# A change to a kernel

A Trainium2 kernel in Tile. Each change is traced through the code before it is run; then its result is given, and at the end why.

## The inputs

From the reference program:

~~~python
D_MODEL = 2048
BATCH = 1
SEQ = 1024
DEPTH = 1
D_MIX = D_MODEL
POOL_WIDTH = D_MIX // 2
SSM_WIDTH = D_MIX - POOL_WIDTH
POOL_WINDOWS = (2, 4, 8, 16)
N_POOL_GROUPS = len(POOL_WINDOWS)
POOL_GROUP = POOL_WIDTH // N_POOL_GROUPS
SSM_GROUP = 16
N_SSM_GROUPS = SSM_WIDTH // SSM_GROUP
SSM_STATE = 64
PLE_DIM = 256
EPS = 1e-6
DT_MIN = 1e-3
DT_MAX = 1e-1
A_RE_MAX = -1e-4
kernel_name = "hybrid_pool_s5_parallel_heads"
_drawn_inputs = setup_inputs
def setup_inputs(seed: int = 0) -> dict:
    key = jax.random.key(seed)
    ks = jax.random.split(key, 20)
    f32 = jnp.float32
    n = lambda k, shape, s: jax.random.normal(k, shape, f32) * s
    x = jax.random.normal(ks[0], (BATCH, SEQ, D_MODEL), f32)
    p = jax.random.normal(ks[1], (DEPTH, BATCH, SEQ, PLE_DIM), f32)
    norm_gain = 1.0 + n(ks[2], (DEPTH, D_MODEL), 0.02)
    w_in = n(ks[3], (DEPTH, D_MODEL, 2 * D_MIX), D_MODEL ** -0.5)
    w_pool = n(ks[4], (DEPTH, N_POOL_GROUPS, POOL_GROUP, POOL_GROUP), POOL_GROUP ** -0.5)
    pool_scale = 1.0 + n(ks[5], (DEPTH, POOL_WIDTH), 0.02)
    a_re = -0.5 + n(ks[6], (DEPTH, N_SSM_GROUPS, SSM_STATE), 0.01)
    a_im = (math.pi * jnp.arange(SSM_STATE, dtype=f32))[None, None, :] + n(
        ks[7], (DEPTH, N_SSM_GROUPS, SSM_STATE), 0.01)
    log_dt = jax.random.uniform(ks[8], (DEPTH, N_SSM_GROUPS), f32,
                                math.log(DT_MIN), math.log(DT_MAX))
    b_scale = (2.0 * SSM_GROUP) ** -0.5
    b_re = n(ks[9], (DEPTH, N_SSM_GROUPS, SSM_STATE, SSM_GROUP), b_scale)
    b_im = n(ks[10], (DEPTH, N_SSM_GROUPS, SSM_STATE, SSM_GROUP), b_scale)
    c_scale = SSM_STATE ** -0.5
    c_re = n(ks[11], (DEPTH, N_SSM_GROUPS, SSM_GROUP, SSM_STATE), c_scale)
    c_im = n(ks[12], (DEPTH, N_SSM_GROUPS, SSM_GROUP, SSM_STATE), c_scale)
    d_skip = n(ks[13], (DEPTH, SSM_WIDTH), 1.0)
    w_glu = n(ks[14], (DEPTH, SSM_WIDTH, 2 * SSM_WIDTH), SSM_WIDTH ** -0.5)
    w_out = n(ks[15], (DEPTH, D_MIX, D_MODEL), D_MIX ** -0.5)
    w_ple = n(ks[16], (DEPTH, PLE_DIM, D_MODEL), PLE_DIM ** -0.5)
    w_ple_gate = n(ks[17], (DEPTH, D_MODEL, D_MODEL), D_MODEL ** -0.5)
    final_gain = 1.0 + n(ks[18], (D_MODEL,), 0.02)
    return {"x": x, "p": p, "norm_gain": norm_gain, "w_in": w_in, "w_pool": w_pool,
            "pool_scale": pool_scale, "a_re": a_re, "a_im": a_im, "log_dt": log_dt,
            "b_re": b_re, "b_im": b_im, "c_re": c_re, "c_im": c_im, "d_skip": d_skip,
            "w_glu": w_glu, "w_out": w_out, "w_ple": w_ple, "w_ple_gate": w_ple_gate,
            "final_gain": final_gain}
def setup_inputs(seed=0):
    import zlib
    import numpy as np
    out = dict(_drawn_inputs(seed))
    spreads = {}
    factors = {'norm_gain': 5.666,
     'pool_scale': 22.026,
     'a_re': 64.0,
     'a_im': 41.92,
     'log_dt': 42.184,
     'b_re': 58.896,
     'b_im': 58.88,
     'c_re': 59.28,
     'c_im': 58.264,
     'final_gain': 8.054,
     'p': 7.946,
     'w_ple': 7.938,
     'w_ple_gate': 8.0}
    for name, (base, spread) in spreads.items():
        noise = np.random.default_rng([zlib.crc32(name.encode()), seed]).standard_normal(out[name].shape)
        drawn = base * np.exp(spread * noise) if base else spread * noise
        out[name] = __import__('jax').numpy.asarray(drawn.astype(out[name].dtype))
    for name, factor in factors.items():
        out[name] = (out[name] * factor).astype(out[name].dtype)
    return out
~~~

## The kernel

This version passes the check below. Parts that the changes do not touch are left out, as marked.

~~~python
from contextlib import ExitStack
import concourse.bass as bass
import concourse.tile as tile
from concourse import mybir
from concourse._compat import with_exitstack
from concourse.masks import make_identity
F32 = mybir.dt.float32
F32R = mybir.dt.float32r
I32 = mybir.dt.int32
AF = mybir.ActivationFunctionType
ALU = mybir.AluOpType
PSUM = bass.MemoryType.PSUM
DRAM = bass.MemoryType.DRAM
P = 128
L = 1024
HT = 512
D = 2048
KD = D // P
W = 1024
KW = W // P
G = 64
N = 64
C = 16
T = 8
NC = L // T
EPS = 1e-6
A_RE_MAX = -1e-4
MAGIC = 12582912.0
@with_exitstack
def hybrid_trunk(ctx: ExitStack, tc: tile.TileContext, x, p, norm_gain, w_in, w_pool, pool_scale,
                 a_re, a_im, log_dt, b_re, b_im, c_re, c_im, d_skip, w_glu, w_out, w_ple,
                 w_ple_gate, final_gain, out):
    nc = tc.nc
    sp = nc.sync
    dve = nc.vector
    act = nc.scalar
    pool = nc.gpsimd
    pe = nc.tensor
    x = x[0]
    p = p[0, 0]
    out = out[0]
    w_in = w_in[0].rearrange("(k p) c -> p k c", p=P)
    w_pool = w_pool[0]
    w_glu = w_glu[0].rearrange("(k p) c -> p k c", p=P)
    w_out = w_out[0].rearrange("(k p) c -> p k c", p=P)
    w_ple = w_ple[0].rearrange("(k p) c -> p k c", p=P)
    w_ple_gate = w_ple_gate[0].rearrange("(k p) c -> p k c", p=P)
    cst = ctx.enter_context(tc.tile_pool(name="cst", bufs=1))
    s_p = ctx.enter_context(tc.tile_pool(name="s_p", bufs=32))
    q_p = ctx.enter_context(tc.tile_pool(name="q_p", bufs=2))
    r_p = ctx.enter_context(tc.tile_pool(name="r_p", bufs=3))
    w_p = ctx.enter_context(tc.tile_pool(name="w_p", bufs=5))
    st_p = ctx.enter_context(tc.tile_pool(name="st_p", bufs=12))
    mm_p = ctx.enter_context(tc.tile_pool(name="mm_p", bufs=4, space=PSUM))
    aux_p = ctx.enter_context(tc.tile_pool(name="aux_p", bufs=4, space=PSUM))
    dr = ctx.enter_context(tc.tile_pool(name="dr", bufs=1, space=DRAM))
    ctx.enter_context(tc.manual_schedule())
    xT_d = dr.tile([D, L], F32, name="xT_d")
    u_d = dr.tile([W, T, NC], F32, name="u_d")
    g_d = dr.tile([W, T, NC], F32, name="g_d")
    sg_d = dr.tile([W, L], F32, name="sg_d")
    pg_d = dr.tile([W, L], F32, name="pg_d")
    ya_d = dr.tile([W, L], F32, name="ya_d")
    h_d = dr.tile([D, L], F32, name="h_d")
    B_d = dr.tile([P, G, P], F32, name="B_d")
    L_d = dr.tile([P, G, P], F32, name="L_d")
    K_d = dr.tile([G * C * P + P], F32, name="K_d")
    def st(dt=F32, shape=(P, HT), name="st"):
        return st_p.tile(list(shape), dt, tag="st", name=name)
    def slot(name):
        return s_p.tile([P, 2, HT], F32R, tag="S", name=name)
    def aux(name="aux"):
        return aux_p.tile([P, HT], F32, tag="aux", name=name)
    def f(ap):
        return ap.bitcast(F32)
    def tt(eng, o, a, b, op):
        eng.tensor_tensor(out=o, in0=a, in1=b, op=op)
    def ts(eng, o, a, s1, op0, s2=None, op1=None):
        if op1 is None:
            eng.tensor_scalar(out=o, in0=a, scalar1=s1, scalar2=None, op0=op0)
        else:
            eng.tensor_scalar(out=o, in0=a, scalar1=s1, scalar2=s2, op0=op0, op1=op1)
    def stt(o, a, s, b, op0, op1):
        dve.scalar_tensor_tensor(out=o, in0=a, scalar=s, in1=b, op0=op0, op1=op1)
    par = st(name="par")[0:40, 0:P]
    sp.dma_start(out=par[0:16], in_=norm_gain[0].rearrange("(k p) -> k p", p=P))
    sp.dma_start(out=par[16:32], in_=final_gain.rearrange("(k p) -> k p", p=P))
    sp.dma_start(out=par[32:40], in_=pool_scale[0].rearrange("(k p) -> k p", p=P))
    ident = cst.tile([P, P], F32, name="ident")
    make_identity(nc, ident)
    ones = cst.tile([P, P], F32, name="ones")
    dve.memset(ones, 1.0)
    inv = cst.tile([P, 16], F32, name="inv")
    for i in range(16):
        pool.memset(inv[:, i:i + 1], 1.0 / (i + 1))
    sgn = cst.tile([P, 2], F32, name="sgn")
# ... lines 97 to 100 left out
    mhalf = cst.tile([P, 4], F32, name="mhalf")
    pool.memset(mhalf, -0.5)
    AR = cst.tile([P, 64], F32, name="AR")
    AI = cst.tile([P, 64], F32, name="AI")
    AR2 = cst.tile([P, 64], F32, name="AR2")
    AI2 = cst.tile([P, 64], F32, name="AI2")
    tA = cst.tile([P, 64], F32, name="tA")
    tB = cst.tile([P, 64], F32, name="tB")
    dT = cst.tile([16, G], F32, name="dT")
    parT = cst.tile([P, 40], F32, name="parT")
    mask = cst.tile([P, T], F32, name="mask")
    mk = st(name="mk")[0:T, 0:P]
    pool.memset(mk, 0.0)
    for i in range(T):
        pool.memset(mk.rearrange("p (c i) -> p c i", i=T)[0:T - i, :, i], 1.0)
    rstd = cst.tile([P, L], F32, tag="rs", name="rstd")
    ssq = cst.tile([P, 2, 4, 8], F32, name="ssq")
    rs4 = cst.tile([P, 2, 4], F32, name="rs4")
    chunks = []
    steps = []
    def chunk(ap, nk):
        chunks.append({"ap": ap, "nk": nk, "raw": None, "last": None})
        return len(chunks) - 1
    def step(ch, kk, mats, pre=(), post=()):
        chunks[ch]["last"] = len(steps)
        n = sum(1 for _ in mats)
        steps.append({"ch": ch, "kk": kk, "mats": mats, "pre": list(pre), "post": list(post),
                      "w": None, "dur": 1.28 * n})
        return steps[-1]
    acts = {}
    banks = {}
    bg = []
    clock = [0.0, 0.0]
    late = []
    def store(o, i, n=1):
        late.append([n, o, i])
    def emit_stores(every=False):
        for e in list(late):
            e[0] -= 1
            if e[0] < 0 or every:
                late.remove(e)
                sp.dma_start(out=e[1], in_=e[2])
    def load(c):
        ch = chunks[c]
        ch["raw"] = r_p.tile([P, 4, P], F32, tag="raw", name="raw")
        sp.dma_start(out=ch["raw"][:, 0:ch["nk"]], in_=ch["ap"])
    def split(s):
        sd = steps[s]
        raw = chunks[sd["ch"]]["raw"][:, sd["kk"]:sd["kk"] + 2]
        w = w_p.tile([P, 2, 2, P], F32R, tag="w", name="w")
        act.copy(out=w[:, 0], in_=raw)
        tt(dve, w[:, 1], raw, f(w[:, 0]), ALU.subtract)
        sd["w"] = w
    def run_mats(s):
        sd = steps[s]
        w = sd["w"]
        for key, ks, start, stop in sd["mats"]:
            if start:
                banks[key] = mm_p.tile([P, HT], F32, tag="mm", name="mm")
        for i in range(2):
            for j, (wi, ai) in enumerate(((0, 0), (0, 1), (1, 0))):
                for key, ks, start, stop in sd["mats"]:
                    a = acts[ks[i]]
                    pe.matmul(out=banks[key], lhsT=w[:, wi, i], rhs=a[:, ai],
                              start=start and i == 0 and j == 0, stop=stop and i == 1 and j == 2)
    SA = 4
    state = {"split": 0, "load": 0}
    def emit_loads():
        while state["load"] < len(chunks):
            c = state["load"]
            if c >= 3 and chunks[c - 3]["last"] >= state["split"]:
                return
            load(c)
            state["load"] += 1
    def emit(s):
        emit_loads()
        emit_stores()
        while state["split"] <= min(s + SA, len(steps) - 1):
            split(state["split"])
            state["split"] += 1
        sd = steps[s]
        for fn in sd["pre"]:
            fn()
        while clock[1] <= clock[0]:
            for g in list(bg):
                if next(g, "end") == "end":
                    bg.remove(g)
            clock[1] += 2.56
        run_mats(s)
        clock[0] += sd["dur"]
        for fn in sd["post"]:
            fn()
        sd["w"] = None
    def block(wap, ks, halves, akey, bkey, post):
        n = len(ks)
        for c0 in range(0, n, 4):
            nk = min(4, n - c0)
            ch = chunk(wap[:, c0:c0 + nk], nk)
            for kk in range(0, nk, 2):
                k = c0 + kk
                mats = [((bkey, h), [(akey(ks[k + i]), h) for i in range(2)], k == 0, k + 2 == n)
                        for h in halves]
                last = k + 2 == n
                step(ch, kk, mats, post=[(lambda h=h: post(h)) for h in halves] if last else ())
    xq = {}
    def x_load(h, j):
        if h and j < 6:
            xq[h, j] = s_p.tile([P, 4, 256], F32, tag="S", name="xs")
        else:
            if j % 4 == 0 or (h and j == 6):
                xq["t"] = q_p.tile([P, 4, 4, 256], F32, tag="Q", name="xq")
            xq[h, j] = xq["t"][:, j % 4]
        sp.dma_start(out=xq[h, j],
                     in_=x[h * HT:(h + 1) * HT, j * 256:(j + 1) * 256].rearrange(
                         "(t q) c -> q t c", q=P))
    def x_proc(h, j):
        xr = xq.pop((h, j))
        for d in range(2):
            k = 2 * j + d
            b = aux()
            for i in range(4):
                pe.transpose(b[:, i * P:(i + 1) * P], xr[:, i, d * P:(d + 1) * P], ident)
            xt = st(name="xt")
            act.copy(out=xt, in_=b)
            sl = slot("hn")
            acts[("hn", k), h] = sl
            ts(dve, sl[:, 0], xt, parT[:, k:k + 1], ALU.mult)
            stt(sl[:, 1], xt, parT[:, k:k + 1], f(sl[:, 0]), ALU.mult, ALU.subtract)
            store(xT_d[k * P:(k + 1) * P, h * HT:(h + 1) * HT], xt, 2)
        junk = st(name="junk")
        for i in range(4):
            act.activation(out=junk[:, 0:256], in_=xr[:, i], func=AF.Square,
                           accum_out=ssq[:, h, i, j:j + 1])
    def x_rstd_a(h):
        dve.tensor_reduce(out=rs4[:, h], in_=ssq[:, h], axis=mybir.AxisListType.X, op=ALU.add)
        ts(dve, rs4[:, h], rs4[:, h], 1.0 / D, ALU.mult, EPS, ALU.add)
        tt(pool, rs4[:, h], rs4[:, h], mhalf, ALU.pow)
        dg = st(name="dg")
        for i in range(4):
            ts(dve, dg[:, i * P:(i + 1) * P], ident, rs4[:, h, i:i + 1], ALU.mult)
        xq["dg", h] = dg
    def x_rstd_b(h):
        b = aux()
        dg = xq.pop(("dg", h))
        for i in range(4):
            pe.matmul(out=b[:, i * P:(i + 1) * P], lhsT=ones, rhs=dg[:, i * P:(i + 1) * P],
                      start=True, stop=True)
        act.copy(out=rstd[:, h * HT:(h + 1) * HT], in_=b)
    def rs(h):
        return rstd[:, h * HT:(h + 1) * HT]
    def u_post(mb):
        def post(h):
            o = st(name="u")
            b = banks.pop((("u", mb), h))
            tt(dve, o.rearrange("p (t k) -> p k t", t=T), b.rearrange("p (k t) -> p k t", t=T),
               rs(h).rearrange("p (k t) -> p k t", t=T), ALU.mult)
            store(u_d[mb * P:(mb + 1) * P, :, h * 64:(h + 1) * 64],
                  o.rearrange("p (t k) -> p t k", t=T))
        return post
    def gate_post(nm, mb, dst):
        def post(h):
            a = st(name="ga")
            b = banks.pop(((nm, mb), h))
            tt(dve, a, b, rs(h), ALU.mult)
            s = st(name="gs")
            act.activation(out=s, in_=a, func=AF.Sigmoid)
            tt(pool if nm == "sg" else dve, s, s, a, ALU.mult)
            store(dst[mb * P:(mb + 1) * P, h * HT:(h + 1) * HT], s, 2)
        return post
    def hn_key(k):
        return ("hn", k)
    ALLK = list(range(KD))
    def in_cols(col):
        return w_in[:, :, col * P:(col + 1) * P]
    NH = 3
    for h in range(2):
        for c0 in range(0, KD, 4):
            chs = [chunk(in_cols(16 + mb)[:, c0:c0 + 4], 4) for mb in range(NH)]
            order = [(kk, mb) for kk in (0, 2) for mb in range(NH)]
            if c0 in (4, 8):
                order.sort(key=lambda a: a[1])
            for kk, mb in order:
                k = c0 + kk
                step(chs[mb], kk, [((("u", mb), h), [(("hn", k), h), (("hn", k + 1), h)],
                                    k == 0, k + 2 == KD)],
                     post=[lambda mb=mb, h=h: u_post(mb)(h)] if k + 2 == KD else ())
    for j in range(8):
        at = max(0, 3 * j - 4)
        steps[at]["pre"].append(lambda j=j: x_proc(0, j))
    for j in range(8):
        at = 3 * j + 3
        steps[at]["pre"].insert(0, lambda j=j: x_load(1, j))
        steps[at + 13]["pre"].append(lambda j=j: x_proc(1, j))
    steps[18]["pre"].append(lambda: x_rstd_a(0))
    steps[20]["pre"].append(lambda: x_rstd_b(0))
    steps[39]["pre"].append(lambda: x_rstd_a(1))
    steps[42]["pre"].append(lambda: x_rstd_b(1))
    for mb in range(NH, KW):
        block(in_cols(16 + mb), ALLK, (0, 1), hn_key, ("u", mb), u_post(mb))
    pr = {}
    def wait(n):
        for _ in range(n):
            yield
    def both(*gens):
        gens = list(gens)
        while gens:
            gens = [g for g in gens if next(g, "end") != "end"]
            yield
    def ss_prep():
        qa = q_p.tile([P, 4096], F32, tag="Q", name="qa")
        qb = q_p.tile([P, 4096], F32, tag="Q", name="qb")
        PR = qa[:, 0:576].rearrange("p (i g) -> p i g", i=9)
        PI = qa[:, 576:1152].rearrange("p (i g) -> p i g", i=9)
# ... lines 314 to 322 left out
        for j in range(2):
            sp.dma_start(out=nav[:, 0, j], in_=a_re[0])
            sp.dma_start(out=nav[:, 1, j], in_=a_im[0])
        sp.dma_start(out=na[0:64, 256:272], in_=d_skip[0].rearrange("(g c) -> g c", c=C))
        sp.dma_start(out=tmp[:, 0], in_=log_dt[0].partition_broadcast(P))
        nb = qb[0:64, 0:2048].rearrange("g (q c) -> g q c", c=C)
        for r, src in enumerate((b_re, b_im)):
# ... lines 330 to 403 left out
        for lo, n in ((7, 1), (6, 2), (4, 4)):
# ... lines 405 to 428 left out
        def bc(v):
            return v.unsqueeze(2).to_broadcast([P, G, C])
# ... lines 431 to 439 left out
    def bc4(v, g0):
        return v[:, g0:g0 + 4].unsqueeze(2).to_broadcast([P, 4, T, C])
    def pw(v, g0, i0):
        return v[:, i0:i0 + T, g0:g0 + 4].rearrange("p i g -> p g i").unsqueeze(3).to_broadcast(
            [P, 4, T, C])
# ... lines 445 to 470 left out
        sp.dma_start(out=K_d[G * C * P:].unsqueeze(0), in_=z[0:1, 0:P])
# ... lines 472 to 530 left out
    V = {}
    def u_rows(dst, g0):
        sp.dma_start(out=dst.rearrange("p (g k) -> p g k", g=4),
                     in_=u_d.rearrange("(g c) t k -> (c t) g k", c=C)[:, g0:g0 + 4])
    def ss_v():
        for i in range(2):
            V[i] = q_p.tile([P, 64, 64], F32, tag="Q", name="V")
        tiles = {}
        def ld(g0):
            if g0 < G:
                bt = st(name="vb")
                ut = st(name="vu")
                sp.dma_start(out=bt.rearrange("p (g m) -> p g m", g=4), in_=B_d[:, g0:g0 + 4])
                u_rows(ut, g0)
                tiles[g0] = bt, ut
# ... lines 546 to 549 left out
        for g0 in range(0, G, 4):
# ... lines 551 to 568 left out
            yield
    def cmul(eng, cur, prev, ar, ai, t1, t2):
        tt(eng, t1, prev, ar, ALU.mult)
        n = len(prev.shape)
        a, b = ("p (r c) -> p r c", 1) if n == 2 else ("p k (r c) -> p k r c", 2)
        sw = prev.rearrange(a, r=2)
        sw = sw[:, ::-1] if n == 2 else sw[:, :, ::-1]
        tt(eng, t2.rearrange(a, r=2), sw, ai.rearrange(a, r=2), ALU.mult)
        tt(eng, cur, cur, t1, ALU.add)
        tt(eng, cur, cur, t2, ALU.add)
    def bulk(eng, cur, prev):
        n = cur.shape[1]
        t1 = st(name="t1")[:, 0:n * 64].rearrange("p (k c) -> p k c", c=64)
        t2 = st(name="t2")[:, 0:n * 64].rearrange("p (k c) -> p k c", c=64)
        cmul(eng, cur, prev, AR.unsqueeze(1).to_broadcast([P, n, 64]),
             AI.unsqueeze(1).to_broadcast([P, n, 64]), t1, t2)
# ... lines 585 to 608 left out
        tiles = {}
        def ld(g0):
            if g0 >= G:
                return
            lt, ttl, ut, sv = (st(name=nm) for nm in ("yl", "yt", "yu", "ys"))
            sp.dma_start(out=lt.rearrange("p (g m) -> p g m", g=4), in_=L_d[:, g0:g0 + 4])
            kr = K_d[g0 * C * P:]
            sp.dma_start(out=ttl.rearrange("p (g m) -> p g m", g=4),
                         in_=bass.AP(tensor=kr.tensor, offset=kr.offset,
                                     ap=[[C, P], [C * P, 4], [1, P]]))
            u_rows(ut, g0)
            tiles[g0] = lt, ttl, ut, sv
        def mask_t(g0):
            lt, tr, ut, sv = tiles[g0]
            tm = st(name="ytm")
            tt(pool, tm.rearrange("p (g c i) -> p g i c", g=4, i=T),
               tr.rearrange("p (g i c) -> p g i c", g=4, i=T),
               mask.unsqueeze(1).unsqueeze(3).to_broadcast([P, 4, T, C]), ALU.mult)
            tiles[g0] = lt, tm, ut, sv
# ... lines 628 to 676 left out
    def ssm():
        yield from ss_prep()
        yield from both(ss_b(), ss_l())
        yield
        yield from ss_v()
        yield from ss_scan()
        yield from ss_y()
    steps[40]["pre"].append(lambda: bg.append(ssm()))
    for mb in range(KW):
        block(in_cols(24 + mb), ALLK, (0, 1), hn_key, ("sg", mb), gate_post("sg", mb, sg_d))
    for mb in range(KW):
        block(in_cols(8 + mb), ALLK, (0, 1), hn_key, ("pg", mb), gate_post("pg", mb, pg_d))
    pw_t = {}
    def pool_start(gi):
        pw_t["f", gi] = q_p.tile([P, 4, L], F32, tag="Q", name="pf")
    def v_post(mb):
        def post(h):
            if ("f", mb // 2) not in pw_t:
                pool_start(mb // 2)
            b = banks.pop((("pi", mb), h))
            v = pw_t["f", mb // 2][:, mb % 2, h * HT:(h + 1) * HT]
            tt(dve, v, b, rs(h), ALU.mult)
        return post
    def pool_win(gi, m):
# ... lines 701 to 719 left out
        if m == 0:
            pw_t["r", gi] = q_p.tile([P, 2, 2, L], F32R, tag="Q", name="pd")
# ... lines 722 to 729 left out
    def pg_load(mb):
        for h in range(2):
            pgt[mb, h] = st(name="pgt")
            sp.dma_start(out=pgt[mb, h], in_=pg_d[mb * P:(mb + 1) * P, h * HT:(h + 1) * HT])
    def ya_post(mb):
        def post(h):
            b = banks.pop((("pm", mb), h))
            g = pgt.pop((mb, h))
            stt(g, b, parT[:, 32 + mb:33 + mb], g, ALU.mult, ALU.mult)
            store(ya_d[mb * P:(mb + 1) * P, h * HT:(h + 1) * HT], g)
        return post
    def in_block(mb, halves=(0, 1)):
        block(in_cols(mb), ALLK, halves, hn_key, ("pi", mb), v_post(mb))
        if 1 in halves:
            steps[-1]["post"].append(lambda: bg.append(pool_win(mb // 2, mb % 2)))
    def pool_mm(gi):
        for m in range(2):
            mb = 2 * gi + m
            s0 = len(steps)
            wv = w_pool[gi].rearrange("(k q) c -> q k c", q=P)[:, :, m * P:(m + 1) * P]
            block(wv, [2 * gi, 2 * gi + 1], (0, 1), lambda k: ("pd", k), ("pm", mb), ya_post(mb))
            steps[s0 - 1]["pre"].append(lambda mb=mb: pg_load(mb))
    in_block(6)
    in_block(7)
# ... lines 754 to 761 left out
    pool_mm(0)
    i_last0 = len(steps)
    in_block(2, (1,))
    in_block(3, (1,))
    i_last1 = len(steps)
    ygt = {}
    def gT_load(ct, h):
        t = st(name="gt")
        sp.dma_start(out=t.rearrange("p (t k) -> p t k", t=T),
                     in_=g_d[ct * P:(ct + 1) * P, :, h * 64:(h + 1) * 64])
        ygt[ct, h] = t
    def gT_split(ct, h):
        t = ygt.pop((ct, h)).rearrange("p (t k) -> p t k", t=T)[:, ::-1]
        sl = slot("g")
        acts[("g", ct), h] = sl
        hi = sl[:, 0].rearrange("p (k t) -> p t k", t=T)
        lo = sl[:, 1].rearrange("p (k t) -> p t k", t=T)
        act.copy(out=hi, in_=t)
        tt(dve, lo, t, f(hi), ALU.subtract)
    def glu_post_b(j):
        def post(h):
            b = banks.pop((("gb", j), h))
            s = st(name="sb")
            act.activation(out=s, in_=b, func=AF.Sigmoid)
            ygt["s", j, h] = s
        return post
    def glu_post_a(j):
        def post(h):
            a = banks.pop((("ga", j), h))
            s = ygt.pop(("s", j, h))
            sg = ygt.pop(("sg", j, h))
            tt(dve, s, a, s, ALU.mult)
            tt(pool, s, s, sg, ALU.mult)
            sl = slot("yb")
            acts[("yb", j), h] = sl
            act.copy(out=sl[:, 0], in_=s)
            tt(dve, sl[:, 1], s, f(sl[:, 0]), ALU.subtract)
        return post
    def sg_load(j, h):
        ygt["sg", j, h] = st(name="sgt")
        sp.dma_start(out=ygt["sg", j, h], in_=sg_d[j * P:(j + 1) * P, h * HT:(h + 1) * HT])
    GK = list(range(KW))
    def glu(j, halves):
        block(w_glu[:, :, W + j * P:W + (j + 1) * P], GK, halves, lambda k: ("g", k), ("gb", j),
              glu_post_b(j))
        s0 = len(steps)
        block(w_glu[:, :, j * P:(j + 1) * P], GK, halves, lambda k: ("g", k), ("ga", j),
              glu_post_a(j))
        for h in halves:
            steps[s0]["pre"].append(lambda h=h: sg_load(j, h))
    i_glu = len(steps)
    glu(0, (0,))
    glu(1, (0,))
    pool_mm(1)
    i_glu1 = len(steps)
    glu(0, (1,))
    glu(1, (1,))
    i_glu2 = len(steps)
    for j in range(2, KW):
        glu(j, (0, 1))
# ... lines 822 to 827 left out
    def ya_load(ct, h):
        yat[ct, h] = st(name="yat")
        sp.dma_start(out=yat[ct, h], in_=ya_d[ct * P:(ct + 1) * P, h * HT:(h + 1) * HT])
    def ya_split(ct, h):
        t = yat.pop((ct, h))
        if h == 0:
            if ct % 4 == 0:
                yat["q", ct // 4] = q_p.tile([P, 4, 2, HT], F32R, tag="Q", name="yaq")
            sl = yat["q", ct // 4][:, ct % 4]
        else:
            sl = slot("ya")
        acts[("ya", ct), h] = sl
        act.copy(out=sl[:, 0], in_=t)
        tt(dve, sl[:, 1], t, f(sl[:, 0]), ALU.subtract)
    for ct in range(KW):
        steps[i_glu2 + 8 + 2 * ct]["pre"].append(lambda ct=ct: ya_load(ct, 0))
        steps[i_glu2 + 10 + 2 * ct]["pre"].append(lambda ct=ct: ya_split(ct, 0))
    xtl = {}
    def xt_load(mb, h):
        xtl[mb, h] = st(name="xtl")
        sp.dma_start(out=xtl[mb, h], in_=xT_d[mb * P:(mb + 1) * P, h * HT:(h + 1) * HT])
    def h_post(mb):
        def post(h):
            b = banks.pop((("h", mb), h))
            t = xtl.pop((mb, h))
            tt(dve, t, b, t, ALU.add)
            store(h_d[mb * P:(mb + 1) * P, h * HT:(h + 1) * HT], t)
        return post
    YK = [("ya", k) for k in range(KW)] + [("yb", k) for k in range(KW)]
    def o_block(mb, halves):
        block(w_out[:, :, mb * P:(mb + 1) * P], YK, halves, lambda k: k, ("h", mb), h_post(mb))
        for h in halves:
            steps[-3]["pre"].append(lambda h=h: xt_load(mb, h))
    i_c = len(steps)
    for h in range(2):
        for mb in range(3):
            o_block(mb, (h,))
    for ct in range(KW):
        steps[i_c + 2 * ct]["pre"].append(lambda ct=ct: ya_load(ct, 1))
        steps[i_c + 2 * ct + 2]["pre"].append(lambda ct=ct: ya_split(ct, 1))
    for mb in range(3, KD - 3):
        o_block(mb, (0, 1))
    i_c2 = len(steps)
    for h in range(2):
        for mb in range(KD - 3, KD):
            o_block(mb, (h,))
    i_d = len(steps)
    hl = {}
    def h_load(k, h):
        hl[k, h] = st(name="hl")
        sp.dma_start(out=hl[k, h], in_=h_d[k * P:(k + 1) * P, h * HT:(h + 1) * HT])
    def h_split(k, h):
        t = hl.pop((k, h))
        sl = slot("h")
        acts[("h", k), h] = sl
        act.copy(out=sl[:, 0], in_=t)
        tt(dve, sl[:, 1], t, f(sl[:, 0]), ALU.subtract)
    def p_load(k, h):
        hl["p", k, h] = st(name="pl")
        sp.dma_start(out=hl["p", k, h].rearrange("q (t c) -> q t c", t=4),
                     in_=p[h * HT:(h + 1) * HT, k * P:(k + 1) * P].rearrange(
                         "(t q) c -> q t c", q=P))
    def p_proc(k, h):
        t = hl.pop(("p", k, h))
        b = aux()
        for i in range(4):
            pe.transpose(b[:, i * P:(i + 1) * P], t[:, i * P:(i + 1) * P], ident)
        sl = slot("p")
        acts[("p", k), h] = sl
        act.copy(out=sl[:, 0], in_=b)
        tt(dve, sl[:, 1], b, f(sl[:, 0]), ALU.subtract)
    fin = {}
    o4 = cst.tile([P, 2, 4], F32, name="o4")
    def hs_pre(mb, h):
        hs = st(name="hs")
        a = acts[("h", mb), h]
        tt(pool, hs, f(a[:, 0]), f(a[:, 1]), ALU.add)
        fin["hs", mb, h] = hs
    def g_post(mb):
        def post(h):
            b = banks.pop((("dg", mb), h))
            s = st(name="sig")
            act.activation(out=s, in_=b, func=AF.Sigmoid)
            fin["sig", mb, h] = s
            b = banks.pop((("dp", mb), h))
            hs = fin.pop(("hs", mb, h))
            tt(dve, s, b, s, ALU.mult)
            tt(dve, hs, s, hs, ALU.add)
            acc = fin["acc"][:, h]
            if mb == 0:
                tt(pool, acc, hs, hs, ALU.mult)
            else:
                tt(pool, s, hs, hs, ALU.mult)
                tt(pool, acc, acc, s, ALU.add)
            g = st(name="h2g")
            act.activation(out=g, in_=hs, func=AF.Identity, scale=parT[:, 16 + mb:17 + mb])
            fin["g", mb, h] = g
        return post
    def back(mb, h):
        g = fin.pop(("g", mb, h))
        if mb % 4 == 0:
            fin["b", h] = [aux("bk") for _ in range(4)]
        if mb == 0:
            fin["nat", h] = [q_p.tile([P, 2, D], F32, tag="Q", name="nat") for _ in range(2)]
        for i in range(4):
            pe.transpose(fin["b", h][i][:, (mb % 4) * P:(mb % 4 + 1) * P],
                         g[:, i * P:(i + 1) * P], ident)
        if mb % 4 == 3:
            for i in range(4):
                o = fin["nat", h][i // 2][:, i % 2, (mb - 3) * P:(mb + 1) * P]
                if i % 2:
                    dve.tensor_copy(out=o, in_=fin["b", h][i])
                else:
                    act.copy(out=o, in_=fin["b", h][i])
            del fin["b", h]
    def final(h):
        b = aux()
        acc = fin["acc"][:, h]
        for i in range(4):
            pe.matmul(out=b[:, 2 * i:2 * i + 2], lhsT=acc[:, i * P:(i + 1) * P], rhs=ones[:, 0:2],
                      start=True, stop=True)
        ts(dve, o4[:, h], b[:, 0:8].rearrange("p (i j) -> p i j", j=2)[:, :, 0], 1.0 / D, ALU.mult,
           EPS, ALU.add)
        tt(pool, o4[:, h], o4[:, h], mhalf, ALU.pow)
        for i in range(4):
            n = fin["nat", h][i // 2][:, i % 2]
            for j in range(2):
                o = n[:, j * 1024:(j + 1) * 1024]
                if j:
                    act.activation(out=o, in_=o, func=AF.Identity, scale=o4[:, h, i:i + 1])
                else:
                    ts(dve, o, o, o4[:, h, i:i + 1], ALU.mult)
                store(out[h * HT + i * P:h * HT + (i + 1) * P, j * 1024:(j + 1) * 1024], o)
            yield
    def acc_start():
        fin["acc"] = cst.tile([P, 2, HT], F32, tag="rs", name="acc")
    for h in range(2):
        for mb in range(KD):
            s0 = len(steps)
            block(w_ple[:, :, mb * P:(mb + 1) * P], [0, 1], (h,), lambda k: ("p", k), ("dp", mb),
                  lambda h: None)
            block(w_ple_gate[:, :, mb * P:(mb + 1) * P], ALLK, (h,), lambda k: ("h", k),
                  ("dg", mb), g_post(mb))
            steps[s0 + 2]["pre"].append(lambda mb=mb, h=h: hs_pre(mb, h))
            if mb:
                steps[s0 + 4]["pre"].append(lambda mb=mb, h=h: back(mb - 1, h))
            elif h:
                steps[s0 + 4]["pre"].append(lambda: back(KD - 1, 0))
                steps[s0 + 6]["pre"].append(lambda: bg.append(final(0)))
    i_d1 = i_d + 9 * KD
    steps[i_d]["pre"].append(acc_start)
    pos = 0
    for k in range(2):
        steps[i_c2 + 4 * k]["pre"].append(lambda k=k: p_load(k, 0))
        steps[i_c2 + 4 * k + 3]["pre"].append(lambda k=k: p_proc(k, 0))
    for k in range(KD):
        at = i_c2 + 8 + k if k < 6 else i_c2 + 24 + 1 + k
        steps[at]["pre"].append(lambda k=k: h_load(k, 0))
        steps[at + 3]["pre"].append(lambda k=k: h_split(k, 0))
    for k in range(2):
        steps[i_d + 2 + 3 * k]["pre"].append(lambda k=k: p_load(k, 1))
        steps[i_d + 5 + 3 * k]["pre"].append(lambda k=k: p_proc(k, 1))
    for k in range(KD):
        at = i_d + 32 + 7 * k if k < 12 else i_d1 - 7 + (k - 12) * 2
        steps[at]["pre"].append(lambda k=k: h_load(k, 1))
        steps[at + 3]["pre"].append(lambda k=k: h_split(k, 1))
    for j in range(2):
        x_load(0, j)
    b0 = aux()
    pe.transpose(b0[:, 0:40], par, ident[0:40, 0:40])
    pe.transpose(b0[:, 40:48], mk, ident[0:T, 0:T])
    dve.tensor_copy(out=parT, in_=b0[:, 0:40])
    dve.tensor_copy(out=mask, in_=b0[:, 40:48])
    emit_loads()
    for j in range(2, 8):
        x_load(0, j)
    for s in range(len(steps)):
        emit(s)
    assert not bg, "state-space work left over"
    back(KD - 1, 1)
    for _ in final(1):
        emit_stores(True)
_INS = ["x", "p", "norm_gain", "w_in", "w_pool", "pool_scale", "a_re", "a_im", "log_dt", "b_re",
        "b_im", "c_re", "c_im", "d_skip", "w_glu", "w_out", "w_ple", "w_ple_gate", "final_gain"]
_OUTS = [((1, 1024, 2048), "float32")]
def kernel(**inputs):
    import numpy as _np
    import concourse.bacc as _bacc
    import concourse.tile as _tile
    from concourse import mybir as _mybir
    from concourse.bass_utils import run_bass_kernel_spmd as _run
    nc = _bacc.Bacc("TRN2", target_bir_lowering=False, num_devices=1)
    arrays, args = {}, []
    for name in _INS:
        a = _np.ascontiguousarray(inputs[name])
        arrays[f"in_{name}_dram"] = a
        args.append(nc.dram_tensor(f"in_{name}_dram", a.shape, _mybir.dt.from_np(a.dtype),
                                   kind="ExternalInput").ap())
    for i, (shape, dtype) in enumerate(_OUTS):
        dt = _mybir.dt.from_np(_np.dtype(dtype))
        args.append(nc.dram_tensor(f"out_{i}_dram", shape, dt, kind="ExternalOutput").ap())
    with _tile.TileContext(nc) as tc:
        hybrid_trunk(tc, *args)
    r = _run(nc, [arrays], core_ids=[0])
    got = tuple(r.results[0][f"out_{i}_dram"] for i in range(len(_OUTS)))
    return got[0]
~~~

## The check

Each version is built for the chip and then run in the instruction-level simulator with its race detector on. The run must end, and the outputs must be finite and agree with the reference within bounds. A version can fail by a data race, a semaphore race, a deadlock, NaN or inf, wrong values, a read of memory that it has not written, or a refusal by the build. The simulator fills memory that was never written with NaN and refuses most reads of bytes that still belong to an earlier tile. Tile gives a tile its slot at its first write; tiles of one tag take their slots in the order in which the code first writes them, while other ready work may be reordered; a deadlock over slots is found when the kernel is built.

## Change 1, to the kernel above

~~~diff
--- before.py
+++ after.py
@@ -26,6 +26,7 @@
 EPS = 1e-6
 A_RE_MAX = -1e-4
 MAGIC = 12582912.0
+NW = 6
 @with_exitstack
 def hybrid_trunk(ctx: ExitStack, tc: tile.TileContext, x, p, norm_gain, w_in, w_pool, pool_scale,
                  a_re, a_im, log_dt, b_re, b_im, c_re, c_im, d_skip, w_glu, w_out, w_ple,
@@ -49,8 +50,8 @@
     s_p = ctx.enter_context(tc.tile_pool(name="s_p", bufs=32))
     q_p = ctx.enter_context(tc.tile_pool(name="q_p", bufs=2))
     r_p = ctx.enter_context(tc.tile_pool(name="r_p", bufs=3))
-    w_p = ctx.enter_context(tc.tile_pool(name="w_p", bufs=5))
-    st_p = ctx.enter_context(tc.tile_pool(name="st_p", bufs=12))
+    w_p = ctx.enter_context(tc.tile_pool(name="w_p", bufs=NW))
+    st_p = ctx.enter_context(tc.tile_pool(name="st_p", bufs=11))
     mm_p = ctx.enter_context(tc.tile_pool(name="mm_p", bufs=4, space=PSUM))
     aux_p = ctx.enter_context(tc.tile_pool(name="aux_p", bufs=4, space=PSUM))
     dr = ctx.enter_context(tc.tile_pool(name="dr", bufs=1, space=DRAM))
@@ -123,10 +124,13 @@
         return len(chunks) - 1
     def step(ch, kk, mats, pre=(), post=()):
         chunks[ch]["last"] = len(steps)
-        n = sum(1 for _ in mats)
         steps.append({"ch": ch, "kk": kk, "mats": mats, "pre": list(pre), "post": list(post),
-                      "w": None, "dur": 1.28 * n})
-        return steps[-1]
+                      "w": None, "nw": 1, "dur": 1.28 * len(mats)})
+    def wide_step(ch, mats, post=()):
+        if ch is not None:
+            chunks[ch]["last"] = len(steps)
+        steps.append({"ch": ch, "kk": None, "mats": mats, "pre": [], "post": list(post),
+                      "w": None, "nw": 0 if ch is None else 2, "dur": 0.64 * len(mats)})
     acts = {}
     banks = {}
     bg = []
@@ -143,17 +147,42 @@
     def load(c):
         ch = chunks[c]
         ch["raw"] = r_p.tile([P, 4, P], F32, tag="raw", name="raw")
-        sp.dma_start(out=ch["raw"][:, 0:ch["nk"]], in_=ch["ap"])
+        o = ch["raw"][:, 0:ch["nk"]]
+        if len(ch["ap"].shape) == 2:
+            o = o.rearrange("p a c -> p (a c)")
+        sp.dma_start(out=o, in_=ch["ap"])
     def split(s):
         sd = steps[s]
+        if sd["ch"] is None:
+            return
+        if sd["kk"] is None:
+            raw = chunks[sd["ch"]]["raw"].rearrange("p a c -> p (a c)")
+            sd["w"] = split_wide(raw)
+            return
         raw = chunks[sd["ch"]]["raw"][:, sd["kk"]:sd["kk"] + 2]
         w = w_p.tile([P, 2, 2, P], F32R, tag="w", name="w")
         act.copy(out=w[:, 0], in_=raw)
         tt(dve, w[:, 1], raw, f(w[:, 0]), ALU.subtract)
         sd["w"] = w
+    def split_wide(raw):
+        hi, lo = (w_p.tile([P, 2, 2, P], F32R, tag="w", name="w").rearrange(
+            "p a b c -> p (a b c)") for _ in range(2))
+        act.copy(out=hi, in_=raw)
+        tt(dve, lo, raw, f(hi), ALU.subtract)
+        return hi, lo
     def run_mats(s):
         sd = steps[s]
         w = sd["w"]
+        if sd["kk"] is None:
+            for key, new, ak, cols, wk, start, stop in sd["mats"]:
+                if start:
+                    banks[key] = new()
+                hi, lo = w or acts[wk]
+                a = acts[ak]
+                for j, (ai, b) in enumerate(((0, hi), (0, lo), (1, hi))):
+                    pe.matmul(out=banks[key], lhsT=a[:, ai, cols], rhs=b, start=start and j == 0,
+                              stop=stop and j == 2)
+            return
         for key, ks, start, stop in sd["mats"]:
             if start:
                 banks[key] = mm_p.tile([P, HT], F32, tag="mm", name="mm")
@@ -175,7 +204,8 @@
     def emit(s):
         emit_loads()
         emit_stores()
-        while state["split"] <= min(s + SA, len(steps) - 1):
+        while (state["split"] <= min(s + SA, len(steps) - 1)
+               and sum(d["nw"] for d in steps[s:state["split"] + 1]) <= NW):
             split(state["split"])
             state["split"] += 1
         sd = steps[s]
@@ -898,85 +928,147 @@
         tt(dve, sl[:, 1], b, f(sl[:, 0]), ALU.subtract)
     fin = {}
     o4 = cst.tile([P, 2, 4], F32, name="o4")
-    def hs_pre(mb, h):
+    CG = 4
+    GW = D // CG
+    def fg_load():
+        t = cst.tile([P, L], F32, tag="rs", name="fg")
+        sp.dma_start(out=t, in_=final_gain[0:L].partition_broadcast(P))
+        fin["fg"] = [t[:, 0:GW], t[:, GW:]] + [st(name="fg") for _ in range(2)]
+        for i in range(2):
+            sp.dma_start(out=fin["fg"][2 + i],
+                         in_=final_gain[L + i * GW:L + (i + 1) * GW].partition_broadcast(P))
+    def nat(h, tb):
+        return fin["nat", h][tb // 2][:, tb % 2]
+    def hs_pre(k, h):
         hs = st(name="hs")
-        a = acts[("h", mb), h]
+        a = acts[("h", k), h]
         tt(pool, hs, f(a[:, 0]), f(a[:, 1]), ALU.add)
-        fin["hs", mb, h] = hs
-    def g_post(mb):
-        def post(h):
-            b = banks.pop((("dg", mb), h))
-            s = st(name="sig")
-            act.activation(out=s, in_=b, func=AF.Sigmoid)
-            fin["sig", mb, h] = s
-            b = banks.pop((("dp", mb), h))
-            hs = fin.pop(("hs", mb, h))
-            tt(dve, s, b, s, ALU.mult)
-            tt(dve, hs, s, hs, ALU.add)
-            acc = fin["acc"][:, h]
-            if mb == 0:
-                tt(pool, acc, hs, hs, ALU.mult)
+        fin["hs", k, h] = hs
+    def back(k, h):
+        if k == 0:
+            fin["nat", h] = [q_p.tile([P, 2, D], F32, tag="Q", name="nat") for _ in range(2)]
+        hs = fin.pop(("hs", k, h))
+        if k % 4 == 0:
+            fin["b"] = [aux("bk") for _ in range(4)]
+        for tb in range(4):
+            pe.transpose(fin["b"][tb][:, (k % 4) * P:(k % 4 + 1) * P],
+                         hs[:, tb * P:(tb + 1) * P], ident)
+    def back_copy(cg, h):
+        for tb in range(4):
+            o = nat(h, tb)[:, cg * GW:(cg + 1) * GW]
+            if tb % 2:
+                dve.tensor_copy(out=o, in_=fin["b"][tb])
             else:
-                tt(pool, s, hs, hs, ALU.mult)
-                tt(pool, acc, acc, s, ALU.add)
-            g = st(name="h2g")
-            act.activation(out=g, in_=hs, func=AF.Identity, scale=parT[:, 16 + mb:17 + mb])
-            fin["g", mb, h] = g
-        return post
-    def back(mb, h):
-        g = fin.pop(("g", mb, h))
-        if mb % 4 == 0:
-            fin["b", h] = [aux("bk") for _ in range(4)]
-        if mb == 0:
-            fin["nat", h] = [q_p.tile([P, 2, D], F32, tag="Q", name="nat") for _ in range(2)]
-        for i in range(4):
-            pe.transpose(fin["b", h][i][:, (mb % 4) * P:(mb % 4 + 1) * P],
-                         g[:, i * P:(i + 1) * P], ident)
-        if mb % 4 == 3:
+                act.copy(out=o, in_=fin["b"][tb])
+        del fin["b"]
+    def join(cg, h, tb):
+        s = st(name="sig")
+        act.activation(out=s, in_=banks.pop(("dg", cg, h, tb)), func=AF.Sigmoid)
+        tt(dve, s, banks.pop(("dp", cg, h, tb)), s, ALU.mult)
+        o = nat(h, tb)[:, cg * GW:(cg + 1) * GW]
+        tt(dve, o, s, o, ALU.add)
+        act.activation(out=s, in_=o, func=AF.Square, accum_out=ssq[:, h, tb, cg:cg + 1])
+        if not (h and cg == CG - 1):
+            tt(pool, o, o, fin["fg"][cg], ALU.mult)
+    def norm(h, tb):
+        r = o4[:, h, tb:tb + 1]
+        dve.tensor_reduce(out=r, in_=ssq[:, h, tb, 0:CG], axis=mybir.AxisListType.X, op=ALU.add)
+        ts(dve, r, r, 1.0 / D, ALU.mult, EPS, ALU.add)
+        tt(pool, r, r, mhalf[:, 0:1], ALU.pow)
+        return r
+    def final(h):
+        for tb in range(4):
+            r = norm(h, tb)
+            yield
+            for j in range(2):
+                o = nat(h, tb)[:, j * 1024:(j + 1) * 1024]
+                if j:
+                    act.activation(out=o, in_=o, func=AF.Identity, scale=r)
+                else:
+                    ts(dve, o, o, r, ALU.mult)
+            store(out[h * HT + tb * P:h * HT + (tb + 1) * P], nat(h, tb))
+            yield
+    def last(tb):
+        h, n = 1, nat(1, tb)
+        r = norm(h, tb)
+        o = n[:, 3 * GW:]
+        stt(o, o, r, fin["fg"][3], ALU.mult, ALU.mult)
+        act.activation(out=n[:, 0:1024], in_=n[:, 0:1024], func=AF.Identity, scale=r)
+        o = n[:, 2 * GW:3 * GW]
+        ts(dve, o, o, r, ALU.mult)
+        for j in range(2):
+            sp.dma_start(out=out[HT + tb * P:HT + (tb + 1) * P, j * 1024:(j + 1) * 1024],
+                         in_=n[:, j * 1024:(j + 1) * 1024])
+    def wide(cg, h):
+        return w_ple_gate[:, :, cg * GW:(cg + 1) * GW]
+    def tok(tb):
+        return slice(tb * P, (tb + 1) * P)
+    def mm():
+        return mm_p.tile([P, HT], F32, tag="mm", name="mm")
+    def embed(cg, h):
+        for k in range(2):
+            wide_step(chunk(w_ple[:, k, cg * GW:(cg + 1) * GW], 4),
+                      [(("dp", cg, h, tb), aux, (("p", k), h), tok(tb), None, k == 0, k == 1)
+                       for tb in range(4)])
+    for h in range(2):
+        for cg in range(CG):
+            s0 = len(steps)
+            if h and cg == CG - 1:
+                break
+            for k in range(KD):
+                wide_step(chunk(w_ple_gate[:, k, cg * GW:(cg + 1) * GW], 4),
+                          [(("dg", cg, h, tb), mm, (("h", k), h), tok(tb), None, k == 0,
+                            k == KD - 1) for tb in range(4)],
+                          post=[lambda tb=tb, cg=cg, h=h: join(cg, h, tb) for tb in range(4)]
+                          if k == KD - 1 else ())
+                if k == 11:
+                    embed(cg, h)
+            at = s0 + (5 if h and cg == 0 else 1)
             for i in range(4):
-                o = fin["nat", h][i // 2][:, i % 2, (mb - 3) * P:(mb + 1) * P]
-                if i % 2:
-                    dve.tensor_copy(out=o, in_=fin["b", h][i])
-                else:
-                    act.copy(out=o, in_=fin["b", h][i])
-            del fin["b", h]
-    def final(h):
-        b = aux()
-        acc = fin["acc"][:, h]
-        for i in range(4):
-            pe.matmul(out=b[:, 2 * i:2 * i + 2], lhsT=acc[:, i * P:(i + 1) * P], rhs=ones[:, 0:2],
-                      start=True, stop=True)
-        ts(dve, o4[:, h], b[:, 0:8].rearrange("p (i j) -> p i j", j=2)[:, :, 0], 1.0 / D, ALU.mult,
-           EPS, ALU.add)
-        tt(pool, o4[:, h], o4[:, h], mhalf, ALU.pow)
-        for i in range(4):
-            n = fin["nat", h][i // 2][:, i % 2]
-            for j in range(2):
-                o = n[:, j * 1024:(j + 1) * 1024]
-                if j:
-                    act.activation(out=o, in_=o, func=AF.Identity, scale=o4[:, h, i:i + 1])
-                else:
-                    ts(dve, o, o, o4[:, h, i:i + 1], ALU.mult)
-                store(out[h * HT + i * P:h * HT + (i + 1) * P, j * 1024:(j + 1) * 1024], o)
-            yield
-    def acc_start():
-        fin["acc"] = cst.tile([P, 2, HT], F32, tag="rs", name="acc")
-    for h in range(2):
-        for mb in range(KD):
-            s0 = len(steps)
-            block(w_ple[:, :, mb * P:(mb + 1) * P], [0, 1], (h,), lambda k: ("p", k), ("dp", mb),
-                  lambda h: None)
-            block(w_ple_gate[:, :, mb * P:(mb + 1) * P], ALLK, (h,), lambda k: ("h", k),
-                  ("dg", mb), g_post(mb))
-            steps[s0 + 2]["pre"].append(lambda mb=mb, h=h: hs_pre(mb, h))
-            if mb:
-                steps[s0 + 4]["pre"].append(lambda mb=mb, h=h: back(mb - 1, h))
-            elif h:
-                steps[s0 + 4]["pre"].append(lambda: back(KD - 1, 0))
-                steps[s0 + 6]["pre"].append(lambda: bg.append(final(0)))
-    i_d1 = i_d + 9 * KD
-    steps[i_d]["pre"].append(acc_start)
-    pos = 0
+                k = 4 * cg + i
+                steps[at + i]["pre"].append(lambda k=k, h=h: hs_pre(k, h))
+                steps[at + i + 1]["pre"].append(lambda k=k, h=h: back(k, h))
+            steps[at + 5]["pre"].append(lambda cg=cg, h=h: back_copy(cg, h))
+    i_e = len(steps)
+    cg = CG - 1
+    for tb in range(4):
+        for c0 in range(0, KD, 4):
+            wide_step(None, [(("dg", cg, 1, tb), mm, (("h", c0 + i), 1), tok(tb), ("wl", c0 + i),
+                              c0 + i == 0, c0 + i == KD - 1) for i in range(4)],
+                      post=[lambda tb=tb: join(cg, 1, tb), lambda tb=tb: last(tb)]
+                      if tb and c0 == 12 else ())
+        if tb == 0:
+            embed(cg, 1)
+            steps[-1]["post"].extend([lambda: join(cg, 1, 0), lambda: last(0)])
+    for i in range(4):
+        k = 4 * cg + i
+        steps[i_e - 2 + i]["pre"].append(lambda k=k: hs_pre(k, 1))
+        steps[i_e + i // 2]["pre"].append(lambda k=k: back(k, 1))
+    steps[i_e + 2]["pre"].append(lambda: back_copy(cg, 1))
+    wl = {}
+    def wl_load(k):
+        wl[k] = st(name="wlr")
+        sp.dma_start(out=wl[k], in_=w_ple_gate[:, k, cg * GW:])
+    def wl_split(k):
+        raw = wl.pop(k)
+        if k < 14:
+            sl = slot("wl")
+            hi, lo = sl[:, 0], sl[:, 1]
+        elif k == 14:
+            hi, lo = st(F32R, name="wlh"), st(F32R, name="wll")
+        else:
+            acts["wl", k] = split_wide(raw)
+            return
+        acts["wl", k] = hi, lo
+        act.copy(out=hi, in_=raw)
+        tt(dve, lo, raw, f(hi), ALU.subtract)
+    i_d1 = i_d + 18 * CG
+    for k in range(KD):
+        at = i_d1 + 2 + 3 * k if k < 14 else i_d1 + 48 + 2 * (k - 14)
+        steps[at]["pre"].append(lambda k=k: wl_load(k))
+        steps[min(at + 3, i_e) if k < 15 else i_e]["pre"].append(lambda k=k: wl_split(k))
+    steps[i_d + 6]["pre"].append(fg_load)
+    steps[i_d1 + 1]["pre"].append(lambda: bg.append(final(0)))
     for k in range(2):
         steps[i_c2 + 4 * k]["pre"].append(lambda k=k: p_load(k, 0))
         steps[i_c2 + 4 * k + 3]["pre"].append(lambda k=k: p_proc(k, 0))
@@ -985,12 +1077,12 @@
         steps[at]["pre"].append(lambda k=k: h_load(k, 0))
         steps[at + 3]["pre"].append(lambda k=k: h_split(k, 0))
     for k in range(2):
-        steps[i_d + 2 + 3 * k]["pre"].append(lambda k=k: p_load(k, 1))
-        steps[i_d + 5 + 3 * k]["pre"].append(lambda k=k: p_proc(k, 1))
+        steps[i_d1 - 9 + 2 * k]["pre"].append(lambda k=k: p_load(k, 1))
+        steps[i_d1 - 6 + 2 * k]["pre"].append(lambda k=k: p_proc(k, 1))
     for k in range(KD):
-        at = i_d + 32 + 7 * k if k < 12 else i_d1 - 7 + (k - 12) * 2
+        at = i_d + 10 + 3 * k if k < 14 else i_d1 - 13 + (k - 14) * 2
         steps[at]["pre"].append(lambda k=k: h_load(k, 1))
-        steps[at + 3]["pre"].append(lambda k=k: h_split(k, 1))
+        steps[at + 2]["pre"].append(lambda k=k: h_split(k, 1))
     for j in range(2):
         x_load(0, j)
     b0 = aux()
@@ -1004,9 +1096,7 @@
     for s in range(len(steps)):
         emit(s)
     assert not bg, "state-space work left over"
-    back(KD - 1, 1)
-    for _ in final(1):
-        emit_stores(True)
+    emit_stores(True)
 _INS = ["x", "p", "norm_gain", "w_in", "w_pool", "pool_scale", "a_re", "a_im", "log_dt", "b_re",
         "b_im", "c_re", "c_im", "d_skip", "w_glu", "w_out", "w_ple", "w_ple_gate", "final_gain"]
 _OUTS = [((1, 1024, 2048), "float32")]
~~~

### Trace

1. Diff, in order.
 - `NW = 6`: w_p goes from 5 to 6 slots, st_p from 12 to 11.
 - `step` stores `nw`. `wide_step` adds steps with 512-wide weights, `nw` 2 or 0.
 - `load` flattens the raw tile for 2-D chunks. `split_wide` takes two "w" tiles. `run_mats` gets a wide branch whose banks come from `new()`, in tag "mm" or "aux".
 - The `emit` split loop is bounded by the sum of `nw`.
 - The final phase is rewritten token-major: `fg_load` (tag "rs" plus two "st"), `back`/`back_copy` (4 aux, nat in "Q"), `join`, `norm`, `final`, `last`, `embed` (4 aux), and the `wl_*` weights ("S", "st", "w").
 - `p_load`/`p_proc`/`h_load`/`h_split` for h=1 get new step indices.
 - The tail becomes `emit_stores(True)`.

2. Space. A "w" tile is 2·2·128·4 = 2048 B and an "st" tile is 512·4 = 2048 B. 5+12 = 17 slots before, 6+11 = 17 after. The "rs" tile is 4096 B both times. The total does not move.

3. Split budget. Wide steps have `nw` 2, so at step s the splits cover s, s+1 and s+2, which is six "w" tiles. Step s-1's tiles have had their last matmul emitted. Can step s be unsplit? Its own sum is 2, below 6, so no. At i_e the embed steps i_e+4 and i_e+5 take four tiles and `split_wide` for k=15 takes two, six in all. This closes on `<= NW`.

4. Step numbers. One column group has k=0..11 at s0..s0+11, `embed` at s0+12 and s0+13, and k=12..15 at s0+14..s0+17: 18 steps. For h=0 the groups start at i_d+0, 18, 36, 54, so `i_d1 = i_d + 18 * CG` = i_d+72 agrees. For h=1 three groups give i_e = i_d+126.

5. "S" slots (32). For h=0, 16 "h" and 2 "p" make 18. `h_split(k, 1)` at i_d+12+3k for k<14 ends at i_d+51, giving 32. k=14 is split at i_d+61. By then group 3 (from i_d+54) has read h=0 chunks 0..6 for the last time, so slots are free. For h=1, 18 plus 14 "wl" slots is 32, after all h=0 readers. Closed.

6. nat tiles (2 "Q"). Must h=1's first write follow `final(0)`'s stores? `final(0)` joins `bg` at i_d1+1. Each step has `dur` 0.64·4 = 2.56, so about one advance per step; the eighth is at i_d1+8. Its `store` with n=1 is counted down at i_d1+9 and issued at the start of i_d1+10. `back_copy(0, 1)` is a pre of at+5 = i_d1+10, just after it. It fits by exactly one position in emission order, given one advance per step. Float rounding of the two clocks could shift an advance, but nothing printed shows that it does.

7. PSUM "aux" (4 tiles), ordinary group, h=0, cg=0. `back(0)` at s0+2 makes `fin["b"]` with four tiles, filled to s0+5 and copied out by `back_copy` at s0+6. `embed` at s0+12 runs `banks[key] = new()` for tb=0..3: four aux tiles. They are read only in `join`, by `banks.pop(("dp", cg, h, tb))`, in the post of k=15 at s0+17. From s0+12 to s0+17 every aux slot is therefore held. The next `back` is at s0+20. Closed for `back`.

8. Who else asks for an aux tile in such a window? `p_proc` does: `b = aux()` followed by four `pe.transpose(b[...])`. For h=1 it sits at `steps[i_d1 - 6 + 2 * k]`, that is i_d+66 for k=0 and i_d+68 for k=1. Group 3 of h=0 has s0 = i_d+54, `embed` at i_d+66 and i_d+67, and its joins after i_d+71.
 - i_d+66: the pre takes one aux slot; `back_copy(3, 0)` freed the others at i_d+60. `act.copy(out=sl[:, 0], in_=b)` and the DVE subtract read it and it is released. Then the four "dp" tiles take all slots; the one reusing `b` waits only for work emitted earlier. Fine.
 - i_d+67: the second half accumulates into the same four tiles.
 - i_d+68: the pre calls `p_proc(1, 1)`. A fifth aux tile is wanted while ("dp", 3, 0, 0..3) hold all four.

9. What would free one? The DVE multiply in `join(3, 0, tb)`. It takes `s` from the Sigmoid of ("dg", 3, 0, tb), whose accumulation ends with k=15 at i_d+71. Those matmuls are emitted on TensorE after the transposes of i_d+68. So the transpose waits for a slot, the slot for `join`, `join` for the matmuls of i_d+71, and those stand behind the transpose. The Trainium skill's TensorE page says matmuls start and complete in program order, and a transpose is a matmul with transpose mode on; only weight loads are pulled ahead.

10. Could scheduling lift the i_d+68..71 matmuls over the blocked transposes? They do not depend on `p_proc(1, 1)`, so a free reordering could. But the body runs under `ctx.enter_context(tc.manual_schedule())`, which by its name keeps the written order. The replaced code placed `p_proc(k, 1)` at i_d+5 and i_d+8, ahead of `back(0, 0)` at i_d+13, and so never oversubscribed aux. The exact fit in step 6 also points to written order. The cycle stands unless that context permits reordering.

11. Other users. `p_proc(k, 0)` lies before i_d, ahead of the new aux users. At the end, `back(12..15, 1)` runs at i_e and i_e+1 after `join(2, 1, tb)` at i_e-1, and `back_copy` at i_e+2 precedes `embed(3, 1)` at i_e+4. Closed.

12. Values and operands. `join` squares before multiplying by the gain, so the mean square is of the unscaled h. For the last group `last` applies r and `fin["fg"][3]` together. The Pool operands (`o`, `fg`, `hs`, `r`) are in SBUF; PSUM is read by DVE or ACT. "fg" takes the "rs" slot after rstd's last reader, and ssq columns 0..3 are rewritten before `norm`. `last` scales columns 0..1023, 1024..1535 and 1536..2047 once each. Nothing wrong here.

13. Weighing. The one fault is the fifth aux tile at i_d+68, held behind four "dp" tiles whose release needs later TensorE work. It depends on no data or timing and is met during the build, before any value exists. The forecast is a deadlock over slots; the doubt left is whether the manual schedule may move the gate matmuls past the transposes.

Verdict before the run: it deadlocks (chance of passing: 13 in 100).

### Result

The version deadlocked.

~~~text
DeadlockException: Deadlock detected!
Tile aux_12937 (needed by I-12938, InstMatmult from kernel.py::924) is waiting for a slot of tag 'aux' (without tag= or offset=, a tile's tag is its name) of pool 'aux_p' (bufs=4); all of that tag's slots are held by aux_12897, aux_12901, aux_12905, aux_12909.
Tile raw_12975 (needed by I-12976, InstDMACopy from kernel.py::153) is waiting for a slot of tag 'raw' (without tag= or offset=, a tile's tag is its name) of pool 'r_p' (bufs=3); all of that tag's slots are held by raw_12913, raw_12931, raw_12957.
If the tiles on a line above must be live at the same time, raise bufs= for their tag or give some of them another tag.
  line 1119, in kernel: with _tile.TileContext(nc) as tc:
~~~

## Trying a fix

Steps 8 and 9 found it: aux_12937 is the tile of p_proc(1, 1) at i_d+68, and aux_12897, 12901, 12905 and 12909 are the four "dp" banks. Raw_12975 likely waits behind them. Both h=1 calls must fit after back_copy(3, 0) and before embed.

~~~diff
--- before.py
+++ after.py
@@ -1078,6 +1078,6 @@
         steps[at + 3]["pre"].append(lambda k=k: h_split(k, 0))
     for k in range(2):
-        steps[i_d1 - 9 + 2 * k]["pre"].append(lambda k=k: p_load(k, 1))
-        steps[i_d1 - 6 + 2 * k]["pre"].append(lambda k=k: p_proc(k, 1))
+        steps[i_d1 - 11 + 2 * k]["pre"].append(lambda k=k: p_load(k, 1))
+        steps[i_d1 - 8 + 2 * k]["pre"].append(lambda k=k: p_proc(k, 1))
     for k in range(KD):
         at = i_d + 10 + 3 * k if k < 14 else i_d1 - 13 + (k - 14) * 2
~~~

p_proc now falls at i_d+64 and i_d+66, after back_copy(3, 0) at i_d+60 and before the matmuls of embed(3, 0), so its aux tiles need only earlier work. At i_d+64 ten h=0 "S" slots are free again, enough for "h" 14, 15 and both "p". The loads at i_d+61 and i_d+63 leave "st" below 11. The risk left is a later fault that the deadlock hid, such as the exact fit of the nat tiles. Chance of passing: 85 in 100.

The patched version passed the check.

The run confirms that `p_proc` at i_d+64 and i_d+66 builds and agrees with the reference; the patched version was not run on a chip. The patch cures the fault, adding no dependency; it gives up two steps of lateness, holding the "p" slots longer. "Both h=1 calls must fit after back_copy(3, 0) and before embed" is too strong: i_d1 to i_d1+5, after the joins and before `back(0, 1)`, is free in the code too, untested.

## Why change 1 failed

The rule comes from the message and the code: a tile of a full tag may be requested only where the release of some holder needs no work that must itself follow the request, such as work behind the request in an engine's order, as here, or dependent on what the request writes. `aux` has four slots, and `embed` holds them until `join`. Before the change the "dp" banks were in tag "mm", and `p_proc(k, 1)` came ahead of the first `back`, so these lines never met a full `aux`.

On a chip. The build stops while the instructions are being ordered, so no program exists and nothing reaches a chip.

The trace in hindsight. Steps 8 and 9 decided it. i_d+66, i_d+68 and the joins after i_d+71 recount correctly.

Step 3 is off in a side count: "At i_e the embed steps i_e+4 and i_e+5 take four tiles". With `SA = 4`, i_e+5 is split at i_e+1, so at i_e only i_e+4 is split. The total of six, reached a step later, still fits `NW`.

Step 10 rested on a guess, that `manual_schedule` "by its name keeps the written order". The deadlock agrees with it. Step 6's one-position fit for the nat tiles stands unchanged in the patched version, which passed, so its doubt about clock rounding did not come true.

To carry over. When a rewrite makes a phase hold all slots of a tag across several steps, list every other user of that tag scheduled inside the window. Check whether the release needs work that must come after that user, such as TensorE work emitted behind it.
